# A change to a kernel

A Trainium2 kernel in raw Bass. Each change is traced through the code before it is run; then its result is given, and at the end why.

## The inputs

From the reference program:

~~~python
D_MODEL = 1024
BATCH = 1
SEQ = 1024
DEPTH = 2
DEC_BATCH = 8
DEC_SEQ = 8
PAST_LEN = 1024
PAGE_SIZE = 128
N_A = (DEPTH + 1) // 2
N_C = DEPTH // 2
HD = 64
H_A = (D_MODEL // 2) // HD
KVH = 2
HPG = H_A // KVH
L_CMP = 32
L_SEL = 64
N_SEL = 8
WINDOW = 512
ROPE_THETA = 10000.0
Q_BLOCK = 128
FORCE_BONUS = 1.0e4
NEG_INF = -1.0e30
TINY = 1.0e-30
C_B = D_MODEL // 2
CONV_W = 31
D_C = D_MODEL
POOL_WINDOWS = (2, 4, 8, 16)
N_POOL_GROUPS = 4
G_C = D_C // N_POOL_GROUPS
POOL_HIST = max(POOL_WINDOWS) - 1
D_FF = int(math.ceil(8 * D_MODEL / 3 / 256)) * 256
ALPHA = (2 * DEPTH) ** 0.25
BETA = (8 * DEPTH) ** -0.25
Q_COLS = H_A * HD
KV_COLS = KVH * HD
GATE_COLS = 3 * H_A
IN_A = Q_COLS + 6 * KV_COLS + GATE_COLS + 2 * C_B
OUT_A = Q_COLS + C_B
kernel_name = 'nsa_conformer_pool_deepnorm_step'
~~~

The reference program's inputs, by name, type and shape:

~~~text
x_prompt: float32 [1, 1024, 1024]
x_sample: float32 [8, 8, 1024]
cache_kv: float32 [1, 80, 128, 4, 2, 64]
state_win: float32 [1, 8, 512, 2, 2, 64]
state_conv: float32 [1, 8, 30, 512]
state_pool: float32 [1, 8, 15, 1024]
page_table: int32 [8, 8]
w_in_a: float32 [1, 1024, 2328]
w_cmp_k: float32 [1, 32, 64, 64]
pe_cmp_k: float32 [1, 32, 64]
w_cmp_v: float32 [1, 32, 64, 64]
pe_cmp_v: float32 [1, 32, 64]
conv_w: float32 [1, 31, 512]
conv_b: float32 [1, 512]
conv_ln_g: float32 [1, 512]
conv_ln_b: float32 [1, 512]
w_out_a: float32 [1, 1024, 1024]
w_in_c: float32 [1, 1024, 1024]
w_grp_c: float32 [1, 4, 256, 256]
scale_c: float32 [1, 1024]
w_out_c: float32 [1, 1024, 1024]
ln1_g: float32 [2, 1024]
ln1_b: float32 [2, 1024]
ln2_g: float32 [2, 1024]
ln2_b: float32 [2, 1024]
w1: float32 [2, 1024, 2816]
w3: float32 [2, 1024, 2816]
w2: float32 [2, 2816, 1024]
~~~

## The kernel

This version passes the check below. Parts that the changes do not touch are left out, as marked.

~~~python
from contextlib import ExitStack
import concourse.bass as bass
from concourse import mybir
F32 = mybir.dt.float32
F32R = mybir.dt.float32r
I32 = mybir.dt.int32
ACT = mybir.ActivationFunctionType
ALU = mybir.AluOpType
AX = mybir.AxisListType
P = 128
D = 1024
KT = D // P
NP_TOK = 1024
SB, SS = 8, 8
T = NP_TOK + SB * SS
CH = 364
NCH = 3
TP = CH * NCH
LAST = NP_TOK - 2 * CH
# ... lines 20 to 40 left out
PH = 15
PUP = PH + NP_TOK
PUS = PH + SS
PUW = PUP + SB * PUS
# ... lines 45 to 56 left out
POOL_ORDER = [6, 7, 4, 5, 2, 3, 0, 1]
# ... lines 58 to 77 left out
def build(nc, xT, wst, params, consts, att_c, smp_c, cosT, sinT, pe_t, cw_k, cw_v, hist_c, hist_p, invc,
# ... lines 79 to 81 left out
    def place(name, shape, dt, at):
        return nc.alloc_sbuf_tensor_at(name, shape, dt, offset=at)
    def size(*dims):
        n = 4
        for d in dims:
            n *= d
        return -(-n // 32) * 32
# ... lines 89 to 97 left out
    end = nc.sbuf_usable_end // 32 * 32
    XH = place("XH", [P, KT, TP], F32R, r_x)
    XL = place("XL", [P, KT, TP], F32R, r_x + size(KT, TP))
    XHf, XLf = XH[:, :, :].bitcast(F32), XL[:, :, :].bitcast(F32)
    Y = place("Y", [P, KT, TP], F32, r_y)
# ... lines 103 to 125 left out
    assert size(P) + r_t + 4 * size(TP) + 256 + size(QT_N * 24) + 64 + 1024 <= end
# ... lines 127 to 139 left out
    assert 2 * g_bytes + size(24, P) + size(SC_N) <= 2 * size(KT, TP)
# ... lines 141 to 165 left out
    ST = scratch("ST", [P, 288])
    assert a[0] <= r_t + 3 * size(TP), (a[0], r_t)
# ... lines 168 to 174 left out
    HL = ffn_t("HL", [P, 2, TP], F32R)
    HHf = HH[:, :, :].bitcast(F32)
    A1 = ffn_t("A1", [P, TP])
    A3 = ffn_t("A3", [P, TP])
# ... lines 179 to 194 stand in the diff
    with ctx:
        PS = ctx.enter_context(nc.psum_tensor("PS", [P, 8, 512], F32))
        def sem(name):
            return ctx.enter_context(nc.semaphore(name))
        raw_loaded = [sem(f"raw_loaded{i}") for i in range(RING)]
        hi_done, pool_turn = sem("hi_done"), sem("pool_turn")
        w_split = sem("w_split")
        w_free = sem("w_free")
# ... lines 203 to 205 left out
        x_split = sem("x_split")
        full = {s: sem(f"full_{s}") for s in ("in", "out", "f0", "inc", "grp", "outc", "f1")}
        free = {s: sem(f"free_{s}") for s in ("in", "out", "inc", "grp", "outc")}
# ... lines 209 to 240 left out
        ln_in, ln_mean, ln_cent, ln_sq = sem("ln_in"), sem("ln_mean"), sem("ln_cent"), sem("ln_sq")
        ln_var, ln_ve, ln_sqrt, ln_norm, ln_hi, ln_x = (sem("ln_var"), sem("ln_ve"), sem("ln_sqrt"), sem("ln_norm"),
# ... lines 243 to 245 left out
        pool_stored = sem("pool_stored")
        cb_done, up_scaled = sem("cb_done"), sem("up_scaled")
# ... lines 248 to 263 left out
        up_zero, up_in, d_done, dh_done, dl_done, zh_done, zl_done = (
            sem("up_zero"), sem("up_in"), sem("d_done"), sem("dh_done"), sem("dl_done"), sem("zh_done"), sem("zl_done"))
# ... lines 266 to 281 left out
        big = [n for n, u in enumerate(units) if u[2] != "cmp"]
# ... lines 283 to 287 left out
        last_of = {(u[0], u[1]): n for n, u in enumerate(units)}
        OUT_AT = 4
        GU = 1 + 2 * R
        SPLITS = [(QT[:, r, :], QH[:, r, :], QL[:, r, :]) for r in range(R)] + \
# ... lines 292 to 330 left out
        def _(sp):
# ... lines 332 to 349 left out
            for job in range(4):
                page_loads(sp, job, 0)
                if job == 0:
# ... lines 353 to 357 left out
                    sp.dma_start(gsc.rearrange("t n -> n t"), GT[0:24, NP_TOK:T], allow_slow_non_contiguous=True).then_inc(g_out, 16)
            sp.wait_ge(gated, CT)
            sp.dma_start(convT[:, :, 0, :], UE[:, :, NP_TOK:UEP]).then_inc(kv_stored, 16)
# ... lines 361 to 374 left out
            def sample_pages(gi):
                b2 = gi % 2
                for i0 in range(0, 2 * PAGES, BATCH):
                    at = 2 * PAGES * gi + i0
                    pages = [sp.value_load(PTAB[0:1, at + i:at + i + 1], min_val=0, max_val=NPOOL - 1) for i in range(BATCH)]
                    for i, page in enumerate(pages):
# ... lines 381 to 393 left out
            for k in range(KT):
                sp.dma_start(Y[:, k, :], xT[k]).then_inc(x_again, 16)
            weights(EARLY, N_W - EARLY)
        @block.gpsimd
        def _(pool):
            pool.sem_inc(w_split, RING)
            with pool.Fori(0, N_W // RING) as it:
                for s in range(RING):
                    pool.wait_ge(raw_loaded[s], it * 16 + 16)
                    pool.wait_ge(w_free, it * RING + s + 1)
# ... lines 404 to 406 left out
                    pool.tensor_tensor(WL[:, s, :], RAW[:, s, :], WH[:, s, :].bitcast(F32),
                                       ALU.subtract).then_inc(w_split, 1)
        @block.tensor
        def _(pe):
            pe.sem_inc(w_free, RING)
            used = [0]
            def passes(out, w, x, start, stop):
                mm = pe.matmul(out, w[0], x[0], start=start, stop=False)
                if used[0]:
                    mm.then_inc(w_free, used[0])
                    used[0] = 0
                pe.matmul(out, w[1], x[0], start=False, stop=False)
                return pe.matmul(out, w[0], x[1], start=False, stop=stop)
            def weight(s, col):
# ... lines 421 to 433 stand in the diff
            def two_tiles(st, n0, L):
                pe.wait_ge(w_split, n0 + 2 + RING)
                for c in range(NCH):
                    pe.wait_ge(wn_lo, (KT * NCH + 1) * (L - 1) + KT * (c + 1) + (c == NCH - 1))
                    for q in range(2):
                        for k in range(KT):
                            mm = passes(PS[:, 3 * q + c, 0:CH], weight((n0 + q) % RING, k * P),
# ... lines 441 to 450 stand in the diff
                    pe.wait_ge(free[st], n + 1)
                    tile(n0 + n, s, q % 2, st)
                    if mean_of:
                        early_mean(mean_of, n - 1)
                if after_norm:
                    pe.wait_ge(free[st], 2)
                    two_tiles(st, n0, after_norm)
                    done = 2
                else:
                    pe.wait_ge(free[st], 1)
                    tile(n0, n0 % RING, 0, st, x_wait=(st == "in"))
# ... lines 462 to 474 left out
            def early_mean(L, m):
                pe.wait_ge(res_done, KT * (L // 2) + m + 1)
                for c in range(2):
                    mm = pe.matmul(PS[:, 6 + c, 0:CH], ones_d, Y[:, m, c * CH:(c + 1) * CH], start=(m == 0), stop=(m == KT - 1))
                    if used[0] and m < KT - 1:
                        mm.then_inc(w_free, used[0])
                        used[0] = 0
                    if m == KT - 1:
                        mm.then_inc(ln_mean, 1)
            def late_mean(L):
                for k in range(KT):
                    mm = pe.matmul(PS[:, 2, 0:CH], ones_d, Y[:, k, 2 * CH:3 * CH], start=(k == 0), stop=(k == KT - 1))
                    if k == 0 and used[0]:
                        mm.then_inc(w_free, used[0])
                        used[0] = 0
                mm.then_inc(ln_mean, 1)
            def late_var(L, c):
# ... lines 492 to 498 stand in the diff
            def mean(src, ones, nk, b, c):
                pe.wait_ge(ln_in, b + c + 1)
                for k in range(nk):
                    mm = pe.matmul(PS[:, c, 0:CH], ones, src[:, k, c * CH:(c + 1) * CH], start=(k == 0), stop=(k == nk - 1))
                    if k == 0 and used[0]:
                        mm.then_inc(w_free, used[0])
                        used[0] = 0
                mm.then_inc(ln_mean, 1)
            def var(sq, ones, nk, b, c):
                pe.wait_ge(ln_sq, b + c + 1)
                for k in range(nk):
                    mm = pe.matmul(PS[:, 3 + c, 0:CH], ones, sq[:, k, :], start=(k == 0), stop=(k == nk - 1))
                mm.then_inc(ln_var, 1)
# ... lines 512 to 516 left out
            def wide_mean(L, c):
                mean(Y, ones_d, KT, NCH * L, c)
            def wide_var(L, c):
                var(SQ, ones_d, KT, NCH * L, c)
# ... lines 521 to 534 left out
            pe.wait_ge(free["in"], 2 + N_IN)
            pe.wait_ge(pe_loaded, 16 * 2)
            for kind, w in enumerate((CWK, CWV)):
                pe.wait_ge(cw_loaded[kind], 16)
                compress(PS[:, kind, 288:288 + NB + 1], w,
                         lambda p: KV4[:, kind, 0:NP_TOK + NB].rearrange("q (n p) -> q n p", p=NB)[:, :, p])
# ... lines 541 to 552 left out
            for n, (srcs, _, rows) in enumerate(TURNS):
                if n >= 2:
                    pe.wait_ge(turned_out, n - 1)
                for j, (src, _, _) in enumerate(srcs):
# ... lines 557 to 570 left out
            for gi in range(4):
                b2 = gi % 2
                def pairs():
                    for bb in range(2):
                        for g in range(G):
                            j = 2 * bb + g
                            at = NP_TOK + (2 * gi + bb) * SS
# ... lines 578 to 713 left out
            for n, u in enumerate(units):
# ... lines 715 to 729 left out
            def ffn(st, layer, n0):
                def hidden(n, s, bank_set, use):
                    pe.wait_ge(set_free[st][bank_set], use + 1)
                    tile(n, s, bank_set, st)
                def second(n, s, it, last=False):
# ... lines 735 to 737 left out
                    order = [(m, c) for c in range(NCH) for m in range(KT)] if last else \
                        [(m, c) for m in range(KT) for c in range(NCH)]
                    for e, (m, c) in enumerate(order):
                        if last and e == KT + 2:
                            wide_mean(2 * layer + 2, 0)
                        if last and e == 2 * KT + 2:
# ... lines 744 to 747 left out
                        for q in range(2):
                            mm = passes(PS[:, 6 + e % 2, 0:CH], weight((s + q) % RING, m * P),
# ... lines 750 to 752 left out
                    used[0] += 2
# ... lines 754 to 756 left out
                for q in range(2, 4):
                    hidden(n0 + q, (n0 + q) % RING, q % 2, q // 2)
                with pe.Fori(1, FG) as it:
                    at = 6 * it - 2
                    for q in range(2):
                        hidden(at + (n0 + q), (n0 + 4 + q) % RING, q, it * 2)
                    second(at + (n0 + 2), (n0 + 6) % RING, it)
                    for q in range(2):
                        hidden(at + (n0 + 4 + q), (n0 + 8 + q) % RING, q, it * 2 + 1)
                second(n0 + N_FFN - 2, (n0 + N_FFN - 2) % RING, FG, last=True)
                norm_rest(2 * layer + 2)
            ffn("f0", 0, AT_F0)
# ... lines 769 to 775 stand in the diff
                         release=(e % 2 == 1 and m == 1))
            pe.wait_ge(zl_done, 8)
            project("outc", AT_OUTC, KT, mean_of=3)
            ffn("f1", 1, AT_F1)
        @block.scalar
        def _(act):
            for s in free.values():
# ... lines 783 to 785 left out
            def banks(s):
                return PS[:, 3 * s:3 * s + 3, 0:CH]
# ... lines 788 to 791 left out
            for k in range(KT):
                act.wait_ge(x_loaded[k], 16)
                act.activation(XH[:, k, :], XRAW[:, k, :], ACT.Copy).then_inc(x_hi, 1)
            rots = sgs = 0
            act.wait_ge(hist_loaded, 16 * CT)
            for n, name in enumerate(IN_ORDER):
                src = banks(n % 2)
                act.wait_ge(full["in"], n + 1)
                if name in ("ks", "kw") or name[0] == "q":
                    dst = QT[:, int(name[1]), :] if name[0] == "q" else kv(name)
                    act.activation(chunks(dst), src, ACT.Copy).then_inc(rot_full, 1)
                    if rots:
                        act.wait_ge(rot_free, rots)
                    for q in range(4):
                        o = q ^ 1
                        ins = act.activation(chunks(ROT[32 * q:32 * q + 32, :]), src[32 * o:32 * o + 32], ACT.Copy)
# ... lines 808 to 816 left out
                elif name[:2] == "ga":
                    c = int(name[2])
                    act.activation(UE[:, c, CW - 1:CW - 1 + 2 * CH].rearrange("p (c t) -> p c t", c=2), src[:, 0:2, :], ACT.Copy).then_inc(ga_full, 1)
                    act.activation(UE[:, c, CW - 1 + 2 * CH:UEP], src[:, 2, 0:LAST], ACT.Copy).then_inc(ga_full, 1)
                    act.activation(UE[:, c, UEP:].rearrange("p (b u) -> p b u", b=SB)[:, :, CW - 1:],
                                   src[:, 2, LAST:LAST + SB * SS].rearrange("p (b s) -> p b s", b=SB), ACT.Copy).then_inc(ga_full, 1)
# ... lines 823 to 827 left out
                else:
                    act.activation(chunks(kv(name)), src, ACT.Copy).then_inc(kv_evac, 1)
# ... lines 830 to 832 left out
                act.sem_inc(free["in"], 1)
            act.wait_ge(c_loaded, 5 * 16)
            act.wait_ge(kc_stored, 16 * 2)
            for kind in range(2):
                act.dma_start(KV4[:, kind, NP_TOK:NP_TOK + NB], pe_t[:, kind]).then_inc(pe_loaded, 16)
# ... lines 838 to 842 left out
            for n, (srcs, dst, rows) in enumerate(TURNS):
# ... lines 844 to 847 left out
                act.activation(dst, PS[0:rows, 4 + n % 2, 0:4 * P].rearrange("p (j t) -> p j t", j=4), ACT.Copy).then_inc(turned_out, 1)
            act.wait_ge(turned, T_GATE + 1)
            act.activation(GN[:, :, :].rearrange("p i n -> p (i n)"), PS[:, 4 + T_GATE % 2, 0:QT_N * 24], ACT.Copy).then_inc(turned_out, 1)
            act.wait_ge(turned, T_VBD + 1)
            act.wait_ge(vbd_zero, 1)
            for g in range(G):
                for r in range(R):
                    ins = act.activation(VBD[32 * r:32 * r + 32, g, r * HD:(r + 1) * HD],
                                         PS[0:NB, 4 + T_VBD % 2, g * HD:(g + 1) * HD], ACT.Copy)
# ... lines 857 to 860 left out
            for gi in range(4):
                act.wait_ge(s_cexp_in, gi + 1)
                act.activation(ST[:, 32:64], ST[:, 0:32], ACT.Exp, scale=SCALE).then_inc(s_cexp, 1)
                def move(dsts):
                    nonlocal turn
                    act.wait_ge(s_turn, turn + 1)
                    for dst, src in dsts:
                        ins = act.activation(dst, src, ACT.Copy)
                    ins.then_inc(s_turned, 1)
                    turn += 1
                for kind in range(2):
                    act.wait_ge(s_masked, 2 * gi + kind + 1)
                    n = (W_HIST, 8 * P)[kind] + SS
                    act.activation(PB[:, kind, 0:n], PB[:, kind, 0:n], ACT.Exp, bias=ST[:, 200 + kind:201 + kind], scale=SCALE,
# ... lines 875 to 887 left out
            def split_high(n):
                src, hi, _ = SPLITS[n]
                act.activation(hi, src, ACT.Copy).then_inc(q_hi, 1)
            def conv_norm():
# ... lines 892 to 895 left out
                for c in range(NCH):
                    act.wait_ge(ln_cent, c + 1)
                    if c:
                        act.wait_ge(ln_var, c)
                    act.activation(SQC[:, :, :], CA[:, :, c * CH:(c + 1) * CH], ACT.Square).then_inc(ln_sq, 1)
                    split_high(R + c)
                for c in range(NCH):
                    act.wait_ge(ln_ve, c + 1)
                    act.activation(RSC[:, c, :], RSC[:, c, :], ACT.Sqrt).then_inc(ln_sqrt, 1)
# ... lines 905 to 912 stand in the diff
                            before_last()
                        act.activation(XH[:, :, T:T + 1], PR[:, bias:bias + KT, None], ACT.Copy).then_inc(wn_hi, 1)
                    for k in range(KT):
                        if k % 4 == 0:
# ... lines 917 to 928 stand in the diff
                    act.wait_ge(wn_scaled, KT * (NCH * (L - 1) + c) + k + 1)
                    y = Y[:, k, c * CH:(c + 1) * CH]
                    act.activation(y, y, ACT.Identity, bias=PR[:, bias + k:bias + k + 1]).then_inc(wn_y, 1)
            def last_norm(L, g_at):
                b = NCH * L
                def square(c):
                    act.wait_ge(wn_cent, 2 * (NCH * (L - 1) + c) + 2)
                    if c:
                        act.wait_ge(ln_var, b + c)
                    act.activation(SQ[:, :, :], Y[:, :, c * CH:(c + 1) * CH], ACT.Square).then_inc(ln_sq, 1)
                def root(c):
                    act.wait_ge(ln_ve, b + c + 1)
                    act.activation(RS[:, c, :], RS[:, c, :], ACT.Sqrt).then_inc(ln_sqrt, 1)
                square(0)
                square(1)
                root(0)
                square(2)
                norm_whole(L, g_at, 0)
                root(1)
                norm_whole(L, g_at, 1)
                root(2)
# ... lines 950 to 952 left out
            act.activation(XH[:, 0:4, NP_TOK:T], MS[:, :, :], ACT.Copy).then_inc(ms_hi, 1)
            def exps(n):
# ... lines 955 to 957 left out
                act.activation(PB[:, n % 2, 0:nk * P], PB[:, n % 2, 0:nk * P], ACT.Exp, bias=ST[:, 224 + n % 2:225 + n % 2],
# ... lines 959 to 962 left out
            def second_half(n):
                if units[n][5] > first[n]:
# ... lines 965 to 967 left out
                    act.activation(PTB[:, n % 2, first[n] * P:units[n][5] * P], PS[:, 5, 0:(units[n][5] - first[n]) * P],
                                   ACT.Copy).then_inc(p_c1, 1)
            def out_high(i):
                act.wait_ge(p_ot, i + 1)
                act.activation(XH[:, 0:4, i * P:(i + 1) * P], PS[:, 5, :].rearrange("p (r q) -> p r q", r=R), ACT.Copy).then_inc(p_ohi, 1)
            cmp_exps(0)
            for n, u in enumerate(units):
# ... lines 975 to 986 left out
            for c in range(CT):
                act.activation(XH[:, 4 + c, :], CA[:, c, :], ACT.Copy).then_inc(cv_hi, 1)
            out_high(QT_N - 1)
            def ffn(st, L, g_at):
                def pair(it, q, first_pair):
# ... lines 992 to 994 left out
                    act.activation(SL[:, :], A1[:, :], ACT.Silu, bias=A1[:, T:T + 1]).then_inc(silu_done[q], 1)
# ... lines 996 to 998 left out
                    act.activation(HH[:, q, :], HT[:, q, :], ACT.Copy).then_inc(hh_done[q], 1)
# ... lines 1000 to 1011 left out
            def pool_loads():
                act.wait_ge(ln_mean, NCH * 3)
                for m in range(KT):
                    act.dma_start(UP[:, m, PUP:].rearrange("p (b u) -> p b u", b=SB)[:, :, 0:PH],
                                  hist_p[:, m]).then_inc(hp_loaded, 16)
# ... lines 1017 to 1040 stand in the diff
            for c in range(NCH):
                norm_whole(2, 16, c)
            act.wait_ge(pool_stored, 16)
            norm_high(3, 32)
            ffn("f1", 3, 32)
            last_norm(4, 48)
            for c in range(NCH):
                act.wait_ge(wn_y, KT * (3 * NCH + c + 1))
                act.dma_start(yT[:, :, c * CH:(c + 1) * CH], Y[:, :, c * CH:(c + 1) * CH]).then_inc(stored, 16)
# ... lines 1050 to 1052 left out
        def _(dve):
            chain = [0]
            def link(ins):
                chain[0] += 1
                ins.then_inc(dv, 1)
                dve.wait_ge(dv, chain[0])
            def banks(s):
                return PS[:, 3 * s:3 * s + 3, 0:CH]
# ... lines 1061 to 1065 left out
            for k in range(KT):
                dve.wait_ge(x_hi, k + 1)
                dve.tensor_tensor(XL[:, k, :], XRAW[:, k, :], XHf[:, k, :], ALU.subtract).then_inc(x_split, 1)
            dve.wait_ge(c_loaded, 5 * 16)
            rots = [0]
            def rope(dst):
                rots[0] += 1
                dve.wait_ge(rot_full, 5 * rots[0])
                dve.tensor_tensor(dst, dst, COS[:, :], ALU.mult).then_inc(dv, 1)
                dve.tensor_tensor(ROT[:, :], ROT[:, :], SIN[:, :], ALU.mult).then_inc(dv, 1)
# ... lines 1076 to 1080 left out
            def gate(c):
                dve.wait_ge(sg_full, c + 1)
                dve.wait_ge(ga_full, 3 * (c + 1))
                dve.tensor_tensor(UE[:, c, CW - 1:UEP], UE[:, c, CW - 1:UEP], SG[:, 0:NP_TOK], ALU.mult).then_inc(dv, 1)
                s = UE[:, c, UEP:].rearrange("p (b u) -> p b u", b=SB)[:, :, CW - 1:]
                dve.tensor_tensor(s, s, SG[:, NP_TOK:T].rearrange("p (b s) -> p b s", b=SB), ALU.mult).then_inc(dv, 1)
# ... lines 1087 to 1090 left out
            def conv(c, taps):
                for j in taps:
                    w = PR[:, PR_CW + c * CW + j:PR_CW + c * CW + j + 1]
                    parts = [(CA[:, c, 0:NP_TOK], UE[:, c, j:j + NP_TOK]),
                             (CA[:, c, NP_TOK:T].rearrange("p (b s) -> p b s", b=SB),
                              UE[:, c, UEP:].rearrange("p (b u) -> p b u", b=SB)[:, :, j:j + SS])]
                    for q, (dst, src) in enumerate(parts):
                        if j == 0:
                            dve.tensor_scalar(dst, src, w, PR[:, PR_CB + c:PR_CB + c + 1], ALU.mult, ALU.add).then_inc(conv_step, 1)
                        else:
                            dve.wait_ge(conv_step, 2 * (c * CW + j) + q - 1)
                            dve.scalar_tensor_tensor(out=dst, in0=src, scalar=w, in1=dst, op0=ALU.mult, op1=ALU.add).then_inc(conv_step, 1)
            dve.memset(CA[:, :, T:TP], 0.0).then_inc(ue_zeroed, 1)
            dve.wait_ge(ue_zeroed, 2)
            dve.wait_ge(hist_loaded, 16 * CT)
            rope(kv("ks"))
# ... lines 1107 to 1128 left out
            link(dve.tensor_copy(QS[:, :, :, :].rearrange("p b r s -> p r b s"),
                                 QT[:, :, NP_TOK:T].rearrange("p r (b s) -> p r b s", b=SB)))
# ... lines 1131 to 1133 left out
            for kind in range(2):
                bias = ST[:, 250 + kind:251 + kind]
# ... lines 1136 to 1148 left out
            for gi in range(4):
# ... lines 1150 to 1154 left out
                dve.tensor_scalar(sc, PS[:, 5, 0:NB], ST[:, 190:191], None, ALU.subtract).then_inc(s_cexp_in, 1)
# ... lines 1156 to 1158 left out
                dve.tensor_scalar(ST[:, 64:96], ST[:, 32:64], ST[:, 191:192], None, ALU.mult).then_inc(s_pc, 1)
# ... lines 1160 to 1162 left out
                def masked(kind, parts):
# ... lines 1164 to 1166 left out
                    dve.tensor_scalar(ST[:, 200 + kind:201 + kind], ST[:, 194:195], -SCALE, None, ALU.mult).then_inc(s_masked, 1)
# ... lines 1168 to 1185 left out
                link(dve.tensor_tensor(ST[:, 204:206], ST[:, 204:206], GNS[:, gi, 2:0:-1], ALU.mult))
                dve.wait_ge(s_pv, 3 * gi + 3)
                o = OC[:, 0, 0, :]
                link(dve.tensor_scalar(o, PS[:, 7, 0:HD], GNS[:, gi, 0:1], None, ALU.mult))
                link(dve.scalar_tensor_tensor(out=o, in0=PS[:, 7, HD:2 * HD], scalar=ST[:, 204:205], in1=o, op0=ALU.mult, op1=ALU.add))
                dve.scalar_tensor_tensor(out=o, in0=PS[:, 7, 2 * HD:3 * HD], scalar=ST[:, 205:206], in1=o, op0=ALU.mult, op1=ALU.add).then_inc(s_mixed, 1)
# ... lines 1192 to 1198 left out
            def centre(x, nk, b, c):
                dve.wait_ge(ln_mean, b + c + 1)
                mean = PS[:, c:c + 1, 0:CH].to_broadcast([P, nk, CH])
                dve.tensor_tensor(x, x, mean, ALU.subtract).then_inc(ln_cent, 1)
            def conv_norm():
                for c in range(NCH):
                    centre(CA[:, :, c * CH:(c + 1) * CH], CT, 0, c)
                for n, (src, hi, lo) in enumerate(SPLITS):
                    dve.wait_ge(q_hi, n + 1)
                    dve.tensor_tensor(lo, src, hi.bitcast(F32), ALU.subtract).then_inc(q_lo, 1)
                for c in range(NCH):
                    dve.wait_ge(ln_var, c + 1)
                    dve.tensor_scalar(RSC[:, c, :], PS[:, 3 + c, 0:CH], EPS, None, ALU.add).then_inc(ln_ve, 1)
                dve.wait_ge(ln_cent, NCH)
            def conv_scale(step):
# ... lines 1214 to 1218 left out
                elif part == 1:
                    link(dve.tensor_tensor(x, x, RSC[:, c:c + 1, :].to_broadcast([P, CT, CH]), ALU.mult))
                else:
                    for k in range(CT):
                        dve.tensor_scalar(x[:, k, :], x[:, k, :], PR[:, PR_CG + k:PR_CG + k + 1], PR[:, PR_CN + k:PR_CN + k + 1],
                                          ALU.mult, ALU.add).then_inc(dv, 1)
# ... lines 1225 to 1227 left out
            def centre_half(L, c, h):
# ... lines 1229 to 1231 left out
                y = Y[:, 4 * h:4 * h + 4, c * CH:(c + 1) * CH]
                dve.tensor_tensor(y, y, PS[:, bank:bank + 1, 0:CH].to_broadcast([P, 4, CH]), ALU.subtract).then_inc(wn_cent, 1)
# ... lines 1234 to 1236 left out
            def low(L, g_at, c, k):
                gain = PR_LN + g_at
                bias = gain + KT
                n_hi = (KT * NCH + 1) * (L - 1) + KT * c + (c == NCH - 1)
                at = slice(c * CH, min((c + 1) * CH, T))
                if c == NCH - 1 and k == 0:
                    dve.wait_ge(wn_hi, n_hi)
                    dve.tensor_tensor(XL[:, :, T:T + 1], PR[:, bias:bias + KT, None], XHf[:, :, T:T + 1], ALU.subtract).then_inc(wn_lo, 1)
# ... lines 1245 to 1247 left out
                dve.scalar_tensor_tensor(out=XL[:, k, at], in0=Y[:, k, at], scalar=PR[:, gain + k:gain + k + 1],
                                         in1=XHf[:, k, at], op0=ALU.mult, op1=ALU.subtract).then_inc(wn_lo, 1)
            def plus_eps(L, c):
                dve.wait_ge(ln_var, NCH * L + c + 1)
                bank = 3 + c if L == 4 else 6 + c % 2
                dve.tensor_scalar(RS[:, c, 0:min(CH, T - c * CH)], PS[:, bank, 0:min(CH, T - c * CH)], EPS, None, ALU.add).then_inc(ln_ve, 1)
            def over(L, c):
                dve.wait_ge(ln_sqrt, NCH * L + c + 1)
                r = RS[:, c, 0:min(CH, T - c * CH)]
                link(dve.reciprocal(r, r))
            def scale(L, g_at, c):
                gain = PR_LN + g_at
                for k in range(KT):
                    y = Y[:, k, c * CH:(c + 1) * CH]
                    dve.scalar_tensor_tensor(out=y, in0=y, scalar=PR[:, gain + k:gain + k + 1], in1=RS[:, c, :],
                                             op0=ALU.mult, op1=ALU.mult).then_inc(wn_scaled, 1)
# ... lines 1264 to 1267 left out
                else:
                    low(L, g_at, c, k)
            def norm_low(L, g_at, done=0):
                for c, k in pieces[done:]:
# ... lines 1272 to 1281 stand in the diff
                scale(L, g_at, 0)
                wide_centre(L, 2)
                for c in range(1, NCH):
                    plus_eps(L, c)
                    over(L, c)
# ... lines 1287 to 1291 left out
            link(dve.tensor_tensor(XL[:, 0:4, NP_TOK:T], MS[:, :, :], XHf[:, 0:4, NP_TOK:T], ALU.subtract))
            link(dve.memset(XH[:, 0:4, T:TP].bitcast(F32), 0.0))
            link(dve.memset(XL[:, 0:4, T:TP].bitcast(F32), 0.0))
            def cmp_probs(n):
# ... lines 1296 to 1307 left out
                dve.tensor_tensor(sc, sc, ST[:, 128:132, None].to_broadcast([P, R, NB]), ALU.subtract).then_inc(p_cin, 1)
                dve.wait_ge(p_cexp, m + 1)
                link(dve.tensor_tensor(sc, sc, cmm[:, None, :].to_broadcast([P, R, NB]), ALU.mult))
# ... lines 1311 to 1313 left out
                dve.tensor_tensor(sc, sc, ST[:, 128:132, None].to_broadcast([P, R, NB]), ALU.mult).then_inc(p_cpc, 1)
                dve.wait_ge(p_cpc, m + 1)
            def select(n):
# ... lines 1317 to 1323 left out
                link(dve.tensor_scalar(SMASK[:, 0:w * 64].rearrange("p (b t) -> p b t", t=64),
                                       ST[:, 160:160 + w, None].to_broadcast([P, w, 64]), BIG, None, ALU.mult))
# ... lines 1326 to 1350 left out
            def mix(m):
# ... lines 1352 to 1357 left out
                link(dve.tensor_tensor(ST[:, 240:244], ST[:, 240:244], gates[:, 2, :], ALU.mult))
                link(dve.tensor_tensor(ST[:, 244:248], ST[:, 244:248], gates[:, 1, :], ALU.mult))
# ... lines 1360 to 1364 left out
                def branch(bank, col):
                    return PS[:, bank, col:col + R * HD].rearrange("p (r d) -> p r d", r=R)
                link(dve.tensor_tensor(o, branch(6, 0), gates[:, 0, :, None].to_broadcast([P, R, HD]), ALU.mult))
                link(dve.tensor_tensor(t, branch(6, R * HD), ST[:, 240:244, None].to_broadcast([P, R, HD]), ALU.mult))
                link(dve.tensor_tensor(o, o, t, ALU.add))
                link(dve.tensor_tensor(t, branch(7, 0), ST[:, 244:248, None].to_broadcast([P, R, HD]), ALU.mult))
                dve.tensor_tensor(o, o, t, ALU.add).then_inc(p_mixed, 1)
                dve.wait_ge(p_mixed, m + 1)
            def out_low(i):
                dve.wait_ge(p_ohi, i + 1)
                dve.tensor_tensor(XL[:, 0:4, i * P:(i + 1) * P], PS[:, 5, :].rearrange("p (r q) -> p r q", r=R),
                                  XHf[:, 0:4, i * P:(i + 1) * P], ALU.subtract).then_inc(p_olo, 1)
# ... lines 1377 to 1380 left out
            for n, u in enumerate(units):
# ... lines 1382 to 1395 left out
            assert side == NCH * CONV_STEPS
            mix(G * QT_N - 1)
            for c in range(CT):
                dve.wait_ge(cv_hi, c + 1)
                dve.tensor_tensor(XL[:, 4 + c, :], CA[:, c, :], XHf[:, 4 + c, :], ALU.subtract).then_inc(cv_lo, 1)
            out_low(QT_N - 1)
            def residual(st, ln):
                for m in range(KT):
                    dve.wait_ge(full[st], m + 1)
                    y = chunks(Y[:, m, :])
                    dve.scalar_tensor_tensor(out=y, in0=y, scalar=ALPHA, in1=banks(m % 2), op0=ALU.mult, op1=ALU.add).then_inc(res_done, 1)
                    dve.wait_ge(res_done, KT * (ln // 2) + m + 1)
                    dve.sem_inc(free[st], 1)
# ... lines 1409 to 1415 stand in the diff
                    dve.sem_inc(set_free[st][0], 1)
                    dve.wait_ge(full[st], it * 4 + (2 * q + 2))
# ... lines 1418 to 1423 stand in the diff
                    dve.wait_ge(ht_done[q], it + (1 + pairs_done[0]))
# ... lines 1425 to 1436 stand in the diff
                            piece(L, 16, *pieces[e - KT - 3])
                        y = Y[:, m, c * CH:(c + 1) * CH]
                        acc = PS[:, 6 + e % 2, 0:CH]
                        dve.wait_ge(y_full[e % 2], it * 12 + (e // 2 - 12 + 1 + 12 * pairs_done[0]))
                        if first_time:
                            ins = dve.scalar_tensor_tensor(out=y, in0=y, scalar=ALPHA, in1=acc, op0=ALU.mult, op1=ALU.add)
                        else:
                            ins = dve.tensor_tensor(y, y, acc, ALU.add)
                        ins.then_inc(y_free[e % 2], 1)
                        if last and m == KT - 1:
# ... lines 1447 to 1464 stand in the diff
                    dve.wait_ge(y_free[0], it * 12 + (1 - 12 + 12 * pairs_done[0]))
                    dve.wait_ge(y_free[1], it * 12 + (1 - 12 + 12 * pairs_done[0]))
                    step(it, False)
                for q in range(2):
                    dve.wait_ge(y_free[q], 1 + 12 * (FG - 1 + pairs_done[0]))
                L = 2 * (pairs_done[0] // FG) + 2
                sums(FG, False, last=True)
# ... lines 1472 to 1476 left out
            norm_low(1, 0)
            ffn("f0", 1, 0)
            norm_low(2, 16, (NCH - 1) * KT - 3)
            dve.memset(UP[:, :, 0:PH], 0.0).then_inc(up_zero, 1)
# ... lines 1481 to 1501 stand in the diff
                    lo = 2 * w - 1
# ... lines 1503 to 1518 stand in the diff
                                         in1=chunks(XHf[:, m, :]), op0=ALU.mult, op1=ALU.subtract).then_inc(zl_done, 1)
                dve.wait_ge(zl_done, e + 1)
                dve.sem_inc(free["grp"], 1)
            for c in range(NCH):
# ... lines 1523 to 1528 left out
def constants():
# ... lines 1530 to 1539 left out
    pos = np.concatenate([np.arange(NP_TOK), np.tile(NP_TOK + np.arange(SS), SB), np.zeros(TP - T, int)])
# ... lines 1541 to 1566 left out
    for g, w in enumerate((2, 4, 8, 16)):
# ... lines 1568 to 1570 left out
def layouts(i):
    import numpy as np
    a = {}
    xs = np.concatenate([i["x_prompt"].reshape(NP_TOK, D), i["x_sample"].reshape(SB * SS, D),
                         np.zeros((TP - T, D), np.float32)], 0)
    a["xT"] = xs.T.reshape(KT, P, TP)
# ... lines 1577 to 1580 left out
    for n, name in enumerate(("kc", "vc", "ks", "vs", "kw", "vw")):
# ... lines 1582 to 1603 left out
    grp = i["w_grp_c"][0][[m // 2 for m in POOL_ORDER[::2]]].reshape(2, 2, 2, P, 2, P)
    grp = grp.transpose(0, 3, 1, 4, 2, 5).reshape(2, P, 1024)
    a["wst"] = np.stack([in_tile(n) for n in IN_ORDER] + list(out_tiles(wo[rows])) + ffn_tiles(0)
                        + list(out_tiles(i["w_in_c"][0])[POOL_ORDER]) + list(grp) + list(out_tiles(i["w_out_c"][0])) + ffn_tiles(1))
    def per_feature(v):
        return v.reshape(-1, P).T
# ... lines 1610 to 1659 left out
~~~

## The check

Each version is built for the chip and then run in the instruction-level simulator with its race detector on. The run must end, and the outputs must be finite and agree with the reference within bounds. A version can fail by a data race, a semaphore race, a deadlock, NaN or inf, wrong values, a read of memory that it has not written, or a refusal by the build. The simulator fills memory that was never written with NaN and refuses most reads of bytes that still belong to an earlier tile.

## Change 1, to the kernel above

~~~diff
--- before.py
+++ after.py
@@ -179,16 +179,18 @@
     SL = ffn_t("SL", [P, TP])
     HT = ffn_t("HT", [P, 2, TP])
     SQ = ffn_t("SQ", [P, KT, CH])
-    assert f[0] <= end - size(NCH, CH) - size(KT)
-    RS = place("RS", [P, NCH, CH], F32, end - size(NCH, CH) - size(KT))
-    CB = place("CB", [P, KT], F32, end - size(KT))
-    SQU = place("SQU", [P, KT, CH], F32, end - size(NCH, CH) - size(KT) - size(KT, CH))
+    assert f[0] <= end - size(NCH, CH) - size(KT) - 32 - 256 - size(KT, CH)
+    RS = place("RS", [P, NCH, CH], F32, end - size(NCH, CH) - size(KT) - 32)
+    CB = place("CB", [P, 2, KT], F32, end - size(KT) - 32)
+    INV = place("INV", [P, 4, 16], F32, end - size(NCH, CH) - size(KT) - 32 - 256)
+    SQU = place("SQU", [P, KT, CH], F32, end - size(NCH, CH) - size(KT) - 32 - 256 - size(KT, CH))
+    SQS = (SQ, SQU)
     UP = place("UP", [P, KT, PUW], F32, r_f)
     s_at = r_f + size(KT, PUW)
     SUM = place("SUM", [P, 2, PUW], F32, s_at)
-    INV = place("INV", [P, 4, 16], F32, s_at + size(2, PUW))
-    POUT = place("POUT", [P, KT, 9, PH], F32, s_at + size(2, PUW) + 256)
-    assert s_at + size(2, PUW) + size(KT, 9, PH) + 256 <= end - size(NCH, CH) - size(KT)
+    POUT = place("POUT", [P, KT, 9, PH], F32, s_at + size(2, PUW))
+    assert f[0] - size(KT, CH) >= s_at
+    assert s_at + size(2, PUW) + size(KT, 9, PH) <= end - size(NCH, CH) - size(KT) - 32 - 256
     SQC = place("SQC", [P, CT, CH], F32, pb_at)
     RSC = place("RSC", [P, NCH, CH], F32, r_t + 3 * size(TP))
     gsc = nc.dram_tensor("gate_bounce", (SB * SS, 24), F32, kind="Internal").ap()
@@ -421,13 +423,17 @@
                 return WH[:, s, col:col + P], WL[:, s, col:col + P]
             def tile(n, s, bank_set, st, col=0, ks=range(KT), release=True, x_wait=False):
                 pe.wait_ge(w_split, n + (1 + RING))
-                for c in range(NCH):
-                    for q, k in enumerate(ks):
-                        if x_wait and c == 0:
-                            pe.wait_ge(x_split, k + 1)
-                        mm = passes(PS[:, 3 * bank_set + c, 0:CH], weight(s, col + q * P),
-                                    (XH[:, k, c * CH:(c + 1) * CH], XL[:, k, c * CH:(c + 1) * CH]),
-                                    q == 0, q == len(ks) - 1)
+                for q, k in enumerate(ks):
+                    if x_wait:
+                        pe.wait_ge(x_split, k + 1)
+                    hi, lo = weight(s, col + q * P)
+                    for w, x in ((hi, XH), (hi, XL), (lo, XH)):
+                        for c in range(NCH):
+                            mm = pe.matmul(PS[:, 3 * bank_set + c, 0:CH], w, x[:, k, c * CH:(c + 1) * CH],
+                                           start=(q == 0 and w is hi and x is XH), stop=(q == len(ks) - 1 and w is lo))
+                            if used[0]:
+                                mm.then_inc(w_free, used[0])
+                                used[0] = 0
                 mm.then_inc(full[st], 1)
                 if release:
                     used[0] += 1
@@ -441,10 +447,10 @@
                                         (XH[:, k, c * CH:(c + 1) * CH], XL[:, k, c * CH:(c + 1) * CH]), k == 0, k == KT - 1)
                         if c == NCH - 1:
                             mm.then_inc(full[st], 1)
-                            if q == 0:
-                                late_var(L, c)
                     if c < NCH - 1:
                         late_var(L, c)
+                    if c == NCH - 2:
+                        late_var(L, c + 1)
                 used[0] += 2
             def project(st, n0, count, after_norm=None, mean_of=None):
                 def one(n, s, q):
@@ -492,7 +498,7 @@
                 pe.wait_ge(ln_sq, NCH * L + c + 1)
                 if c == 2:
                     pe.wait_ge(ln_ve, NCH * L + 1)
-                sq = SQU if L == 2 else SQ
+                sq = SQS[c % 2]
                 for k in range(KT):
                     mm = pe.matmul(PS[:, 6 + c % 2, 0:CH], ones_d, sq[:, k, :], start=(k == 0), stop=(k == KT - 1))
                 mm.then_inc(ln_var, 1)
@@ -769,7 +775,7 @@
             project("inc", AT_INC, KT, after_norm=2)
             for e in range(4):
                 n, g = AT_GRP + e // 2, POOL_ORDER[2 * e] // 2
-                pe.wait_ge(dl_done, 2 * e + 2)
+                pe.wait_ge(dl_done, 4 * e + 4)
                 for m in range(2):
                     pe.wait_ge(free["grp"], 2 * e + m + 1)
                     tile(n, n % RING, m, "grp", col=(e % 2) * 512 + m * 256, ks=range(2 * g, 2 * g + 2),
@@ -905,8 +911,7 @@
             def norm_high(L, g_at, before_last=None):
                 b, gain = NCH * L, PR_LN + g_at
                 bias = gain + KT
-                sq = SQU if L == 2 else SQ
-                for c in range(NCH):
+                def high(c):
                     hi = min((c + 1) * CH, T)
                     if c == NCH - 1:
                         if before_last:
@@ -917,12 +922,22 @@
                             act.wait_ge(wn_cent, 2 * (NCH * (L - 1) + c) + k // 4 + 1)
                         act.activation(XH[:, k, c * CH:hi], Y[:, k, c * CH:hi], ACT.Identity,
                                        scale=PR[:, gain + k:gain + k + 1]).then_inc(wn_hi, 1)
-                    if c:
-                        act.wait_ge(ln_var, b + c)
-                    act.activation(sq[:, :, :], Y[:, :, c * CH:(c + 1) * CH], ACT.Square).then_inc(ln_sq, 1)
-                for c in range(NCH):
+                def square(c):
+                    if c == 2:
+                        act.wait_ge(ln_var, b + 1)
+                    act.activation(SQS[c % 2][:, :, :], Y[:, :, c * CH:(c + 1) * CH], ACT.Square).then_inc(ln_sq, 1)
+                def root(c):
                     act.wait_ge(ln_ve, b + c + 1)
                     act.activation(RS[:, c, :], RS[:, c, :], ACT.Sqrt).then_inc(ln_sqrt, 1)
+                high(0)
+                square(0)
+                high(1)
+                high(2)
+                square(1)
+                square(2)
+                root(0)
+                root(1)
+                root(2)
             def norm_whole(L, g_at, c):
                 bias = PR_LN + g_at + KT
                 for k in range(KT):
@@ -1017,24 +1032,31 @@
                 act.dma_start(INV[:, :, :], invc).then_inc(inv_loaded, 16)
             norm_high(2, 16, pool_loads)
             act.wait_ge(hp_loaded, 16 * KT)
-            for e, m in enumerate(POOL_ORDER):
+            def pooled_state(e):
+                m = POOL_ORDER[e]
                 act.wait_ge(cb_done, e + 1)
+                u = UP[:, m, PUP:].rearrange("p (b u) -> p b u", b=SB)
+                act.activation(u[:, :, 0:PH], u[:, :, 0:PH], ACT.Identity, bias=CB[:, 1, m:m + 1]).then_inc(up_in, 1)
                 act.wait_ge(up_scaled, 3 * e + 3)
-                u = UP[:, m, PH:PUP]
-                act.activation(u, u, ACT.Identity, bias=CB[:, m:m + 1]).then_inc(up_in, 1)
-                u = UP[:, m, PUP:].rearrange("p (b u) -> p b u", b=SB)[:, :, PH:]
-                act.activation(u, u, ACT.Identity, bias=CB[:, m:m + 1]).then_inc(up_in, 1)
-                act.wait_ge(up_in, 4 * e + 2)
-                act.activation(POUT[:, m, 0, :], UP[:, m, NP_TOK:PUP], ACT.Copy).then_inc(up_in, 1)
-                act.activation(POUT[:, m, 1:, :], UP[:, m, PUP:].rearrange("p (b u) -> p b u", b=SB)[:, :, SS:], ACT.Copy).then_inc(up_in, 1)
-            act.wait_ge(up_in, 4 * KT)
-            act.dma_start(poolT, POUT[:, :, :, :]).then_inc(pool_stored, 16)
-            for e, m in enumerate(POOL_ORDER):
+                act.wait_ge(up_in, 3 * e + 1)
+                act.activation(POUT[:, m, 0, :], UP[:, m, NP_TOK:PUP], ACT.Identity, bias=CB[:, 0, m:m + 1]).then_inc(up_in, 1)
+                act.activation(POUT[:, m, 1:, :], u[:, :, SS:], ACT.Identity, bias=CB[:, 0, m:m + 1]).then_inc(up_in, 1)
+            def pooled_high(e):
+                m = POOL_ORDER[e]
                 act.wait_ge(d_done, 2 * (e + 1))
                 act.wait_ge(full["inc"], KT)
                 act.activation(XH[:, m, 0:NP_TOK], UP[:, m, PH:PUP], ACT.Copy).then_inc(dh_done, 1)
                 act.activation(XH[:, m, NP_TOK:T].rearrange("p (b s) -> p b s", b=SB),
                                UP[:, m, PUP:].rearrange("p (b u) -> p b u", b=SB)[:, :, PH:], ACT.Copy).then_inc(dh_done, 1)
+            for e in range(KT):
+                pooled_state(e)
+                if e == KT - 2:
+                    for h in range(KT - 3):
+                        pooled_high(h)
+            act.wait_ge(up_in, 3 * KT)
+            act.dma_start(poolT, POUT[:, :, :, :]).then_inc(pool_stored, 16)
+            for h in range(KT - 3, KT):
+                pooled_high(h)
             for e, m in enumerate(POOL_ORDER):
                 act.wait_ge(full["grp"], 2 * (e // 2) + 2)
                 act.activation(chunks(XH[:, m, :]), banks(e % 2), ACT.Identity, scale=PR[:, PR_SC + m:PR_SC + m + 1]).then_inc(zh_done, 1)
@@ -1272,10 +1294,12 @@
                     piece(L, g_at, c, k)
                 dve.memset(RS[:, NCH - 1, T - (NCH - 1) * CH:CH], 1.0).then_inc(pad_ones, 1)
                 dve.wait_ge(pad_ones, L)
-                for c in range(NCH):
-                    plus_eps(L, c)
-                for c in range(NCH):
-                    over(L, c)
+                plus_eps(L, 0)
+                plus_eps(L, 1)
+                over(L, 0)
+                plus_eps(L, 2)
+                over(L, 1)
+                over(L, 2)
             def last_norm(L, g_at):
                 plus_eps(L, 0)
                 over(L, 0)
@@ -1409,7 +1433,7 @@
                 dve.sem_inc(ln_in, NCH)
             pairs_done = [0]
             def ffn(st, ln, g_at):
-                def hidden(it, q):
+                def read_out(it, q):
                     dve.wait_ge(full[st], it * 4 + (2 * q + 1))
                     dve.tensor_tensor(chunks(A1[:, :]), banks(0), RS[:, :, :], ALU.mult).then_inc(a1_done[q], 1)
                     dve.wait_ge(a1_done[q], it + (1 + pairs_done[0]))
@@ -1418,6 +1442,7 @@
                     dve.tensor_tensor(chunks(A3[:, :]), banks(1), RS[:, :, :], ALU.mult).then_inc(a3_done, 1)
                     dve.wait_ge(a3_done, it * 2 + (q + 1 + 2 * pairs_done[0]))
                     dve.sem_inc(set_free[st][1], 1)
+                def gated_hidden(it, q):
                     dve.wait_ge(silu_done[q], it + (1 + pairs_done[0]))
                     dve.scalar_tensor_tensor(out=HT[:, q, :], in0=A3[:, :], scalar=A3[:, T:T + 1], in1=SL[:, :],
                                              op0=ALU.add, op1=ALU.mult).then_inc(ht_done[q], 1)
@@ -1425,12 +1450,14 @@
                 def hidden_low(it, q):
                     dve.wait_ge(hh_done[q], it + (1 + pairs_done[0]))
                     dve.tensor_tensor(HL[:, q, :], HT[:, q, :], HHf[:, q, :], ALU.subtract).then_inc(hl_done[q], 1)
-                def sums(it, first_time, last=False):
+                def sums(it, first_time, last=False, between=None):
                     order = [(m, c) for c in range(NCH) for m in range(KT)] if last else \
                         [(m, c) for m in range(KT) for c in range(NCH)]
                     if first_time:
                         dve.wait_ge(wn_y, KT * NCH * (2 * (pairs_done[0] // FG) + 1))
                     for e, (m, c) in enumerate(order):
+                        if between and e == 6:
+                            between()
                         if last and L == 4 and c and m in (3, 4):
                             centre_half(L, c - 1, m - 3)
                         if last and L == 2 and e >= KT + 3:
@@ -1447,18 +1474,21 @@
                             for q in range(2):
                                 dve.wait_ge(y_free[q], 1 + 12 * (FG - 1 + pairs_done[0]) + (KT // 2) * (c + 1))
                             dve.sem_inc(ln_in, 1)
-                hidden(0, 0)
+                read_out(0, 0)
+                gated_hidden(0, 0)
                 hidden_low(0, 0)
                 scale(ln, g_at, 0)
-                hidden(0, 1)
+                read_out(0, 1)
+                gated_hidden(0, 1)
                 hidden_low(0, 1)
                 scale(ln, g_at, 1)
                 scale(ln, g_at, 2)
                 def step(it, first_time):
-                    hidden(it, 0)
-                    sums(it, first_time)
+                    read_out(it, 0)
+                    sums(it, first_time, between=lambda: gated_hidden(it, 0))
                     hidden_low(it, 0)
-                    hidden(it, 1)
+                    read_out(it, 1)
+                    gated_hidden(it, 1)
                     hidden_low(it, 1)
                 step(1, True)
                 with dve.Fori(2, FG) as it:
@@ -1481,21 +1511,31 @@
             dve.wait_ge(up_zero, 1)
             dve.wait_ge(hp_loaded, 16 * KT)
             dve.wait_ge(inv_loaded, 16)
+            def pooled_low(e):
+                m = POOL_ORDER[e]
+                dve.wait_ge(dh_done, 2 * e + 2)
+                dve.wait_ge(d_done, 2 * e + 2)
+                dve.tensor_tensor(XL[:, m, 0:NP_TOK], UP[:, m, PH:PUP], XHf[:, m, 0:NP_TOK], ALU.subtract).then_inc(dl_done, 1)
+                dve.tensor_tensor(XL[:, m, NP_TOK:T].rearrange("p (b s) -> p b s", b=SB),
+                                  UP[:, m, PUP:].rearrange("p (b u) -> p b u", b=SB)[:, :, PH:],
+                                  XHf[:, m, NP_TOK:T].rearrange("p (b s) -> p b s", b=SB), ALU.subtract).then_inc(dl_done, 1)
             for e, m in enumerate(POOL_ORDER):
                 group = m // 2
                 dve.wait_ge(full["inc"], e + 1)
                 acc = banks(e % 2)
+                at_b = acc[:, 2, LAST + SB * SS:LAST + SB * SS + 1]
+                link(dve.tensor_copy(CB[:, 0, m:m + 1], at_b))
+                dve.tensor_scalar(CB[:, 1, m:m + 1], at_b, -1.0, None, ALU.mult).then_inc(cb_done, 1)
                 dve.tensor_tensor(UP[:, m, PH:PH + 2 * CH].rearrange("p (c t) -> p c t", c=2), acc[:, 0:2, :],
                                   RS[:, 0:2, :], ALU.mult).then_inc(up_scaled, 1)
                 dve.tensor_tensor(UP[:, m, PH + 2 * CH:PUP], acc[:, 2, 0:LAST], RS[:, 2, 0:LAST], ALU.mult).then_inc(up_scaled, 1)
                 dve.tensor_tensor(UP[:, m, PUP:].rearrange("p (b u) -> p b u", b=SB)[:, :, PH:],
                                   acc[:, 2, LAST:LAST + SB * SS].rearrange("p (b s) -> p b s", b=SB),
                                   RS[:, 2, LAST:LAST + SB * SS].rearrange("p (b s) -> p b s", b=SB), ALU.mult).then_inc(up_scaled, 1)
-                dve.tensor_copy(CB[:, m:m + 1], acc[:, 2, LAST + SB * SS:LAST + SB * SS + 1]).then_inc(cb_done, 1)
                 dve.wait_ge(up_scaled, 3 * e + 3)
                 dve.wait_ge(cb_done, e + 1)
                 dve.sem_inc(free["inc"], 1)
-                dve.wait_ge(up_in, 4 * e + 4)
+                dve.wait_ge(up_in, 3 * e + 1)
                 src, w = UP[:, m, :], 1
                 for s in range(group + 1):
                     dst = SUM[:, s % 2, :]
@@ -1503,16 +1543,15 @@
                     link(dve.tensor_tensor(dst[:, lo:], src[:, lo:], src[:, lo - w:PUW - w], ALU.add))
                     src, w = dst, 2 * w
                 link(dve.tensor_tensor(src[:, PH:PH + 16], src[:, PH:PH + 16], INV[:, group, :], ALU.mult))
+                dve.wait_ge(up_in, 3 * e + 3)
                 for lo, hi in ((PH, PUP), (PUP + PH, PUW)):
                     dve.scalar_tensor_tensor(out=UP[:, m, lo:hi], in0=src[:, lo:hi], scalar=1.0 / w, in1=UP[:, m, lo:hi],
                                              op0=ALU.mult, op1=ALU.subtract).then_inc(d_done, 1)
-                dve.wait_ge(d_done, 2 * e + 2)
-            for e, m in enumerate(POOL_ORDER):
-                dve.wait_ge(dh_done, 2 * e + 2)
-                link(dve.tensor_tensor(XL[:, m, 0:NP_TOK], UP[:, m, PH:PUP], XHf[:, m, 0:NP_TOK], ALU.subtract))
-                dve.tensor_tensor(XL[:, m, NP_TOK:T].rearrange("p (b s) -> p b s", b=SB),
-                                  UP[:, m, PUP:].rearrange("p (b u) -> p b u", b=SB)[:, :, PH:],
-                                  XHf[:, m, NP_TOK:T].rearrange("p (b s) -> p b s", b=SB), ALU.subtract).then_inc(dl_done, 1)
+                if e == KT - 2:
+                    for h in range(2):
+                        pooled_low(h)
+            for h in range(2, KT):
+                pooled_low(h)
             for e, m in enumerate(POOL_ORDER):
                 dve.wait_ge(zh_done, e + 1)
                 dve.scalar_tensor_tensor(out=chunks(XL[:, m, :]), in0=banks(e % 2), scalar=PR[:, PR_SC + m:PR_SC + m + 1],
~~~

### Trace

1. The hunks in order.
   - Layout: RS, CB (now [P,2,KT]), INV and SQU are placed down from `end`; SQS=(SQ,SQU); POUT moves 256 bytes down; asserts change.
   - `tile`: loops become k, then (weight, x) pair, then bank c; touches w_free, full.
   - `two_tiles`: `late_var(L,2)` moves to after c=1. `late_var` picks `SQS[c % 2]`.
   - grp loop: waits dl_done 4e+4.
   - `norm_high`: high/square/root order, SQ or SQU by c.
   - ScalarE pool part: `pooled_state`, `pooled_high`; up_in is 3 per e.
   - `norm_low`: plus_eps and over interleave.
   - FFN: `hidden` splits in two; `gated_hidden` runs inside `sums` at e=6.
   - VectorE pool part: bias evacuated to CB first, `pooled_low` partly inside the loop, a d_done wait removed.

2. Layout. size(NCH,CH)=4384, size(KT)=32. CB takes 64 bytes at end-64; RS is end-4448..end-64; INV is end-4704..end-4448; SQU is 11648 bytes below INV. Do UP and SQ collide? UP is 8*1223*4=39136 bytes. HH, HL and HT (8736 each) with A1, A3 and SL (4384 each) give 39360 before SQ, if these are all the tiles, and the assert demands SQ >= s_at. POUT ends at r_f+53248, and SQU may start from r_f+51008, so those two may overlap. POUT is written after VectorE passed ln_var 9, and norm_high(3) follows `act.wait_ge(pool_stored, 16)`. That overlap is ordered. The total against `end` cannot be formed, since r_f is left out.

3. `tile`. For q=0 the pair (hi,XH) starts each of the three banks once. (hi,XL) and (lo,XH) add. Stop falls on lo at the last k. Each bank has its own start, so by the Trainium skill's PSUM page a start clears bits only in its own bank. `used[0]` goes on the first matmul and full on the last, two different instructions. With x_wait, k waits x_split k+1. The arithmetic is unchanged in value.

4. Norm order, L=1, b=3. Can PE, ScalarE and VectorE lock? PE: c=0 tiles, late_var(0) waits ln_sq 4, from square(0). c=1 tiles, late_var(1) waits ln_sq 5, from square(1), which follows high(2); high(2) needs wn_cent 6, which comes from VectorE and a mean made before two_tiles. late_var(2) waits ln_sq 6 and ln_ve 4. square(2) waits ln_var 4, given by late_var(0). ln_ve 4 is plus_eps(0), after the low pieces, which need wn_hi and wn_cent. No cycle. SQ is rewritten for c=2 only after ln_var 4; SQU is used once. Bank 6 is rewritten after ln_ve 4.

5. VectorE tail of the norm: plus_eps 0, 1, over(0) needs root(0), which follows square(2), which needed only ln_var 4. plus_eps(2) needs ln_var 6, from late_var(2), available. It ends.

6. L=2 with pool_loads. INV is now outside SQ, SQU and SUM; hist DMAs go to UP, below SQ. ln_mean 9 still gates them. SUM overlays SQ, yet its first write follows plus_eps(2,2), hence ln_var 9.

7. Pool arithmetic. UP holds u-b, history gets -b, and prompt padding stays 0. The prompt sum over count elements, rescaled by INV, gives mean(u)-b; subtracting u-b leaves the same difference. POUT adds b back. Column LAST+64=360 is below 364. CB[:,1] is completed through cb_done and CB[:,0] by link before the ScalarE reads.

8. up_in. e=0: history gives 1, POUT 2 and 3; VectorE waits 1 before sums and 3 before overwriting UP. e=6: 19 and 21. e=7: 22 and 24; the store waits 24. Closed.

9. Removed `dve.wait_ge(d_done, 2 * e + 2)`. Does the next SUM write meet the old read? The next trip passes `link(dve.tensor_copy(CB...))`, a later VectorE instruction whose completion is waited for; the skill calls VectorE's queue strict FIFO. pooled_low waits d_done itself.

10. Lock at e=6. ScalarE runs pooled_state(6), then pooled_high(0..4), each waiting full["inc"] 8. PE's eighth inc tile needs free["inc"] 8 = 2+6, given by evacuations e=0..5. VectorE at e=6 waits up_in 19 and 21, sent before pooled_high. Then pooled_low(0) and (1) need dh_done 2 and 4. No lock. XH and XL overwrites follow full["inc"] 8.

11. grp loop. dl_done now counts two per pooled_low, so e=0 waits 4 = pooled_low(0), (1): inputs right. Which PSUM banks are free by then? Both calls stand under `if e == KT - 2`, before VectorE's trip e=7. That trip reads `acc = banks(e % 2)` = set 1, banks 3 to 5: the copy to CB, the negated copy and three multiplies into UP.

12. PE at grp e=0: m=0 writes set 0, banks 0 to 2, last read in VectorE's trip 6 before free["inc"]; safe. m=1 calls `tile(n, n % RING, m, "grp", ...)` with set 1, banks 3 to 5. Its gate is `pe.wait_ge(free["grp"], 2)`. ScalarE raises every semaphore of `free.values()` at the start, and `pe.wait_ge(free["in"], 2 + N_IN)` shows that start value is 2. So it passes with no grp evacuation.

13. Does anything else hold that tile until trip 7 is evacuated? w_split concerns weights, fed by Pool and w_free, not VectorE. free["inc"] 10 would cover trip 7, but no printed line between `project("inc", ...)` and the tile waits for it. The old wait was dl_done 2 from a loop standing after all eight evacuations; moving two calls ahead removed that cover. The end of `project` is left out, and nothing printed supplies the order.

14. By time, the m=0 tile has 18 matmuls of 364 columns, so VectorE may often finish first, but nothing orders it. If both touch a bank together, the PSUM page makes it a collision.

15. FFN split. gated_hidden(it,0) reads A3 and SL before read_out(it,1) rewrites A3, and it is issued before hidden_low(it,0). The first six sums wait only on y_full of the previous pair. No cycle in the printed lines.

16. Weighing: the printed waits of the norm, layout, FFN and pool arithmetic changes hold up. The one open access is PE's write of banks 3 to 5 in grp e=0, m=1 against VectorE's reads of inc result 7. It is unordered on every schedule, so the forecast is that the race detector reports it before any value is compared.

Verdict before the run: it fails with a data race (chance of passing: 9 in 100).

### Result

The version failed with a data race.

~~~text
PsumBankConflict: PSUM bank conflict (core 0): PE WRITE(PS) and the earlier DVE READ(PS) both use PSUM bank 3, partitions 0-31, and nothing orders them: the earlier instruction is DVE instruction #1788 and engine PE is only synchronized with DVE instructions through #1785.
Prior Instruction I-16434 : DVE TensorTensor out=[dt.float32@UP_115_set+1238:[[9784, 128], [1, 728]]] in=[dt.float32@PS_set+1536:[[4096, 128], [512, 2], [1, 364]], dt.float32@RS_111_set:[[1092, 128], [1, 728]]] op=AluOpType.mult  update:S[up_scaled]++1
Current Instruction I-8789 :  PE Matmult wait:S[w_split]>=105 out=[dt.float32@PS_set+1536:[[4096, 128], [1, 364]]] in=[dt.float32r@XH_49_set+6552:[[8736, 128], [1, 364]], dt.float32r@WH_54_set+2304:[[3072, 128], [1, 128]]] start_tensor_calc=True stop_tensor_calc=False tile_size=(128, 128) tile_position=(0, 0) 
~~~

## Trying a fix

Steps 11 to 14 found it: PE's write of bank 3 at `w_split` 105 is grp e=0, m=1; DVE #1788 is trip 7's multiply into UP, beyond #1785, the last instruction of `pooled_low(1)`. PE needs `free["inc"]` 10 for set 1 and 9 for set 0.

~~~diff
--- before.py
+++ after.py
@@ -778,4 +778,5 @@
                 pe.wait_ge(dl_done, 4 * e + 4)
                 for m in range(2):
+                    pe.wait_ge(free["inc"], KT + 1 + m)
                     pe.wait_ge(free["grp"], 2 * e + m + 1)
                     tile(n, n % RING, m, "grp", col=(e % 2) * 512 + m * 256, ks=range(2 * g, 2 * g + 2),
~~~

`free["inc"]` starts at 2 and gains one per evacuation, so 9 covers trip 6 and 10 covers trip 7, whose increment follows `up_scaled` and `cb_done`. Trip 7 depends on `full["inc"]` 8, already issued by PE, and on no grp tile, so the wait closes no cycle. Counts for later e hold at once. The remaining risk is a second fault in the other hunks or left-out lines, hidden by this stop; the printed waits show none. Chance of passing: 88 in 100.

The patched version passed the check.

The patched version passed, so waiting on `free["inc"]` orders the m=1 tile behind trip 7; it was not run on a chip. The patch cures the fault and keeps the early `pooled_low` calls. It gives up only the unsafe overlap of that tile with trip 7's evacuation. The count 9 for set 0 adds no order, because `dl_done` 4 already follows trip 6. The start value 2 rests partly on left-out lines. The other hunks were not tested alone.

## Why change 1 failed

Two engines in the same PSUM bank and the same 32-partition quadrant need an order. The Trainium skill's PSUM page says the hardware does not arbitrate and that such an overlap raises `PSUM_COLLISION`. Before the change, `dl_done` gave that order, since its loop stood after all eight evacuations.

A PE write that comes first would also destroy inc result 7. Whether the two accesses meet on a chip depends on timing (not run).

The trace in hindsight. The forecast was right. Steps 11 to 13 decided it: the early `pooled_low` calls, bank set 1 and the missing wait on trip 7. The message settles the doubt in step 13 about the end of `project`, which is left out: nothing there orders PE behind trip 7.

Step 15 is false in "the first six sums wait only on y_full of the previous pair". For `step(1, True)`, `sums` first runs `dve.wait_ge(wn_y, KT * NCH * (2 * (pairs_done[0] // FG) + 1))`, which is 24 with pairs_done 0.

Step 3's "The arithmetic is unchanged in value" is too strong. `passes` added (w[1], x[0]) before (w[0], x[1]), while the new `tile` adds (hi, XL) before (lo, XH). The products are the same, but the fp32 sums are formed in another order, so their rounding may differ. This has no part in the fault.

Step 4's mean before `two_tiles` and step 12's start value of 2 for the `free` semaphores rest partly on left-out lines. Step 2's total against `end` could not be formed from the printed lines; the patched version passed the build with its asserts.

To carry over. When a consumer loop is moved ahead of the last producer trip, check whether its semaphore also stood for the release of a PSUM bank set. Look for a wait that covers the final evacuation before the next matmul writes that set.
